# A change to a kernel

A Trainium2 kernel in raw Bass. Each change is traced through the code before it is run; then its result is given, and at the end why.

## The inputs

From the reference program:

~~~python
D_MODEL = 1024
BATCH = 1
SEQ = 128
DEPTH = 2
DEC_BATCH = 1
DEC_SEQ = 256
PAST_LEN = 128
GRID_W = 64
HEAD_DIM = 64
ATTN_HEADS = 8
ATTN_KV_HEADS = 2
ATTN_GROUP = ATTN_HEADS // ATTN_KV_HEADS
DIFF_HEADS = 4
DIFF_QK_DIM = 2 * HEAD_DIM
DIFF_V_DIM = 2 * HEAD_DIM
RWKV_HEADS = 8
RWKV_HEAD_DIM = 64
BRANCH_WIDTH = 512
W_LORA = 64
A_LORA = 64
G_LORA = 128
D_FF = 2816
Q_BLOCK = 128
N_BRANCH = 3
N_MOD = 9
ROPE_THETA = 10000.0
ROPE_AXIS_DIM = HEAD_DIM // 2
DEEPNORM_ALPHA = (2.0 * DEPTH) ** 0.25
DEEPNORM_BETA = (8.0 * DEPTH) ** -0.25
LN_EPS = 1e-5
RMS_EPS = 1e-6
RWKV_GN_EPS = 64e-5
A_Q_W = ATTN_HEADS * HEAD_DIM
A_KV_W = ATTN_KV_HEADS * HEAD_DIM
B_QK_W = DIFF_HEADS * DIFF_QK_DIM
B_V_W = DIFF_HEADS * DIFF_V_DIM
C_IN_W = 3 * BRANCH_WIDTH + 2 * W_LORA + 2 * A_LORA + G_LORA
IN_SPLITS = (N_BRANCH * D_MODEL, A_Q_W, A_KV_W, A_KV_W, B_QK_W, B_QK_W, B_V_W, C_IN_W)
IN_WIDTH = sum(IN_SPLITS)
kernel_name = 'hybrid_flow_prefix_trunk'
~~~

The reference program's inputs, by name, type and shape:

~~~text
x_prompt: float32 [1, 128, 1024]
x_sample: float32 [1, 256, 1024]
cache_attn_k: float32 [1, 2, 2, 128, 64]
cache_attn_v: float32 [1, 2, 2, 128, 64]
cache_diff_k: float32 [1, 2, 4, 128, 128]
cache_diff_v: float32 [1, 2, 4, 128, 128]
state_rwkv: float32 [1, 2, 2, 8, 64, 64]
c: float32 [1, 1024]
c_ctx: float32 [1024]
w_mod: float32 [2, 1024, 9216]
b_mod: float32 [2, 9216]
ln_g: float32 [2, 3, 1024]
ln_b: float32 [2, 3, 1024]
ffn_w_in: float32 [2, 2, 1024, 5632]
ffn_w_out: float32 [2, 2, 2816, 1024]
w_in: float32 [2, 1024, 7296]
qk_norm_g: float32 [2, 2, 64]
diff_lambda: float32 [2, 4, 64]
diff_subln_g: float32 [2, 128]
rwkv_mu: float32 [2, 1920]
rwkv_w0: float32 [2, 2, 512]
rwkv_w2: float32 [2, 2, 64, 512]
rwkv_a0: float32 [2, 2, 512]
rwkv_a2: float32 [2, 2, 64, 512]
rwkv_g2: float32 [2, 128, 512]
rwkv_k_k: float32 [2, 512]
rwkv_k_a: float32 [2, 512]
rwkv_r_k: float32 [2, 8, 64]
rwkv_gn_g: float32 [2, 512]
rwkv_gn_b: float32 [2, 512]
w_up: float32 [2, 3, 512, 1024]
w_out: float32 [2, 1024, 1024]
~~~

## The kernel

This version passes the check below. Parts that the changes do not touch are left out, as marked.

~~~python
import math
from contextlib import ExitStack
import numpy as np
import concourse.bass as bass
from concourse import mybir
ALU = mybir.AluOpType
ACT = mybir.ActivationFunctionType
AX_X = mybir.AxisListType.X
F32 = mybir.dt.float32
F32R = mybir.dt.float32r
D = 1024
KD = D // 128
# ... lines 13 to 33 left out
C_BLOCKS = 15
# ... lines 35 to 38 left out
NQ = TOK // CH
# ... lines 40 to 46 left out
RAW, SPL, LOOK = 3, 4, 2
MODR = 3
NSH = KD // 2
PRE = RAW
PRE_Q = 4
LATE_Q = 15
# ... lines 53 to 118 left out
def plan_layer():
# ... lines 120 to 165 left out
    chunk_no = {k: n for n, k in enumerate(chunks)}
    for g in groups:
        if g[0] in ("rot", "vt", "shift"):
            continue
        last[g] = chunk_no[(g + (2,)) if g[0] == "o" else ("u", g[1], g[2] // 2) if g[0] == "u" else g]
    for m in range(EARLY_PB):
        last[("u", 2, m)] = chunk_no[("u", 2, m // 2)]
    return chunk_no, {k: n for n, k in enumerate(groups)}, last
# ... lines 174 to 189 left out
def mod_schedule():
    quads = N_MOD * KD // 4
    units = 2 * quads
    first, late = 8, 6
    steps = 2 * NF
    inner = units - first - late
    after = [first + -(-inner * (i + 1) // steps) for i in range(steps)]
# ... lines 197 to 199 left out
def build(nc, I, O):
    chunk_no, group_no, group_end = plan_layer()
    units, set_turn, turn_unit = plan_attention()
    chunk_list = list(chunk_no)
# ... lines 204 to 211 left out
    with glob:
        def sb(name, shape, dt=F32, ctx=glob):
            return ctx.enter_context(nc.sbuf_tensor(name, shape, dt))
        def sem(name):
            sems.append(glob.enter_context(nc.semaphore(name)))
            return sems[-1]
# ... lines 218 to 227 left out
        with ExitStack() as same:
            raw = sb("raw", [128, RAW, 1024], ctx=same)
        gr2 = sb("gr2", [128, 2 * NQ, 3, CH])
        xt2 = sb("xt2", [128, 2 * NQ, CH])
        ended = chunk_no[("u", 1, KD // 2 - 1)] % SPL
        assert ended == 0 and chunk_no[("u", 1, 1)] % SPL == 2
# ... lines 234 to 251 left out
        eps, half = lam[:, 8:12], lam[:, 12:12 + 2 * NQ].rearrange("p (d q) -> p d q", d=2)
# ... lines 253 to 274 left out
        with ExitStack() as mix:
            cmix = sb("cmix", [128, C_BLOCKS, TOK], ctx=mix)
# ... lines 277 to 302 left out
            with ExitStack() as ph:
# ... lines 304 to 310 left out
                ar = sb("ar", [128, 2, 2, NQ, 2, CH], ctx=ph)
# ... lines 312 to 321 left out
                sg = sb("sg", [128, 2, TOK], ctx=ph)
                aa = sb("aa", [128, 2, TOK], ctx=ph)
                cs = sb("cs", [128, 2, TOK], ctx=ph)
# ... lines 325 to 339 left out
        raw_in = [sem(f"raw_in{i}") for i in range(RAW)]
# ... lines 341 to 350 left out
        d_ready, sq_ready, sq_used = (sem(n) for n in ("d_ready", "sq_ready", "sq_used"))
        tile_sum, tok_sums, stat_ready, spread_t = (sem(n) for n in ("tile_sum", "tok_sums", "stat_ready", "spread_t"))
        var_ready, std_done, n_ready, x_ready = (sem(n) for n in ("var_ready", "std_done", "n_ready", "x_ready"))
        lam_in, lam_b, lam_dot, lam_exp, lam_done = (sem(n) for n in ("lam_in", "lam_b", "lam_dot", "lam_exp", "lam_done"))
        pads, cin_ready, csum_ready, cmix_ready = (sem(n) for n in ("pads", "cin_ready", "csum_ready", "cmix_ready"))
        qsq_ready, qn_ready = sem("qsq_ready"), sem("qn_ready")
        rms_sums, rms_std, rms_inv, rms_spread = (sem(n) for n in ("rms_sums", "rms_std", "rms_inv", "rms_spread"))
        rot_done, rope_ready, swap_done, swap_ready = (sem(n) for n in ("rot_done", "rope_ready", "swap_done", "swap_ready"))
        cache_in, kt_done, kc_ready = (sem(n) for n in ("cache_in", "kt_done", "kc_ready"))
        vt_done, kout_t, kout_ready, kv_out = (sem(n) for n in ("vt_done", "kout_t", "kout_ready", "kv_out"))
        scored, max_done, exp_done, probs_ready = (sem(n) for n in ("scored", "max_done", "exp_done", "probs_ready"))
        probs_t, probs_t_ready, weighted_done = (sem(n) for n in ("probs_t", "probs_t_ready", "weighted_done"))
        tile_read, branch_hi, branch_ready = (sem(n) for n in ("tile_read", "branch_hi", "branch_ready"))
        sub_sq, sub_done = sem("sub_sq"), sem("sub_done")
        sig_done, gated, merged_done, merged_hi = (sem(n) for n in ("sig_done", "gated", "merged_done", "merged_hi"))
        lora_in, lora_act, vtok_t, vtok_ready = (sem(n) for n in ("lora_in", "lora_act", "vtok_t", "vtok_ready"))
        kk_sq, kk_ms, kk_std, rn_ready, rn_t, kk_ready = (
            sem(n) for n in ("kk_sq", "kk_ms", "kk_std", "rn_ready", "rn_t", "kk_ready"))
        lora_decay, decay_done, lora_rate, rate_done, sg_ready = (
            sem(n) for n in ("lora_decay", "decay_done", "lora_rate", "rate_done", "sg_ready"))
# ... lines 371 to 377 stand in the diff
        state_in, state_t, sp_ready = (sem(n) for n in ("state_in", "state_t", "sp_ready"))
        r_done, r_ready, sa_done, sas_ready = (sem(n) for n in ("r_done", "r_ready", "sa_done", "sas_ready"))
        sn_done, o_done, o_read = (sem(n) for n in ("sn_done", "o_done", "o_read"))
        spo_ready, spo_t, snew_ready, st_out = (sem(n) for n in ("spo_ready", "spo_t", "snew_ready", "st_out"))
        gn_mean, gn_moved, gn_taken, gn_var, gnr_ready, gnr_t, key_part = (
            sem(n) for n in ("gn_mean", "gn_moved", "gn_taken", "gn_var", "gnr_ready", "gnr_t", "key_part"))
        bonus_in, bonus_sum, bonus_read, out_gate, out_done = (
            sem(n) for n in ("bonus_in", "bonus_sum", "bonus_read", "out_gate", "out_done"))
        brc_hi_s, brc_ready = sem("brc_hi_done"), sem("brc_ready")
        init_in, x_in, init_t, init_done, y_t, y_done, y_rest, y_out = (
            sem(n) for n in ("init_in", "x_in", "init_t", "init_done", "y_t", "y_done", "y_rest", "y_out"))
        def linker(eng, chain):
            count = {}
            def done(ins, s):
                count[s.name] = count.get(s.name, 0) + 1
                ins.then_inc(s, 1)
                eng.wait_ge(s, count[s.name])
            def link(ins):
                done(ins, chain)
            def freed(ins, key):
# ... lines 398 to 449 left out
        def pre_chunk(sy, v, i, inside):
            if inside:
                last = max(n for n in range(NCHUNK) if n % RAW == i)
# ... lines 453 to 504 left out
        def pre_high(act, done, i, inside):
            act.wait_ge(raw_in[i], 16 * ((len(range(PRE + i, NCHUNK, RAW)) if inside else 0) + 1))
# ... lines 507 to 574 left out
        with nc.Fori(0, DEPTH, hint_back_edge=True) as l:
# ... lines 576 to 603 left out
            with nc.Block() as block:
                @block.sync
                def _(sy):
# ... lines 607 to 614 left out
                    def load_chunk(key):
                        n = chunk_no[key]
# ... lines 617 to 619 left out
                        if n >= RAW + PRE:
                            sy.wait_ge(lo_done, n - RAW + 1 - PRE)
                        sy.dma_start(raw[:, n % RAW, 0:nk * nc_].rearrange("p (k c) -> p k c", k=nk), src
                                     ).then_inc(raw_in[n % RAW], 16)
# ... lines 624 to 629 left out
                    mid = chunk_no[("c", 0)]
# ... lines 631 to 646 left out
                                 lay("cache_diff_v_l").rearrange("l h p d -> p (l h) d")).then_inc(cache_in, 16)
                    sy.dma_start(t3[0:1, 0:256], lay("diff_lambda").rearrange("l a d -> l (a d)")).then_inc(lam_in, 16)
                    stores = chunk_no[("g", 0, KD - 2)]
                    for n in range(mid + LOOK + 4, stores):
                        load_chunk(chunk_list[n])
                    for n in range(NB + 1):
                        wait_freed(sy, ("vt", n))
                    sy.dma_start(O["new_attn_v_l"][bass.ds(l, 1)].rearrange("l h p d -> p (l h) d"),
                                 va[:, 0, :].rearrange("p (h d) -> p h d", h=2)).then_inc(kv_out, 16)
                    sy.dma_start(O["new_diff_v_l"][bass.ds(l, 1)].rearrange("l h p d -> p (l h) d"),
                                 vb[:, 0, :].rearrange("p (h d) -> p h d", h=4)).then_inc(kv_out, 16)
                    sy.wait_ge(kout_ready, 2)
                    sy.dma_start(O["new_attn_k_l"][bass.ds(l, 1)].rearrange("l h p d -> p (l h) d"),
                                 kst[:, 0, :].rearrange("p (h d) -> p h d", h=2)).then_inc(kv_out, 16)
                    sy.dma_start(O["new_diff_k_l"][bass.ds(l, 1)].rearrange("l h p d -> p (l h) d"),
                                 kst[:, 1:5, :]).then_inc(kv_out, 16)
                    up1, rwk = chunk_no[("u", 1, 0)], chunk_no[("u", 2, 0)]
                    for n in range(stores, up1):
                        load_chunk(chunk_list[n])
                    sy.wait_ge(scored, len(set_turn))
# ... lines 667 to 673 stand in the diff
                    for d in range(2):
# ... lines 675 to 688 stand in the diff
                    for p in range(2 * MODR):
                        pre_load(sy, following, p, True)
                        load_chunk(chunk_list[late + p])
                    for n in range(late + 2 * MODR, NCHUNK):
                        load_chunk(chunk_list[n])
                    for i in range(PRE):
                        pre_chunk(sy, following, i, True)
                    for p in range(2 * MODR, 2 * PRE_Q):
                        pre_load(sy, following, p, True)
                    sy.wait_ge(y_done, 2)
                    sy.dma_start(O["y_prompt"][0], xrows[:, 0, :]).then_inc(y_out, 16)
                    sy.wait_ge(y_done, NCH)
                    sy.wait_ge(y_rest, NCH)
                    sy.dma_start(O["y_sample"][0].rearrange("(c p) d -> p c d", p=128), xrows[:, 1:3, :]).then_inc(y_out, 16)
                    sy.wait_ge(st_out, 32)
                    sy.wait_ge(y_out, 32)
                @block.tensor
                def _(pe):
                    def open_group(key):
                        g = group_no[key]
# ... lines 709 to 712 left out
                    def open_chunk(key):
                        if chunk_no[key] >= PRE:
                            pe.wait_ge(lo_done, chunk_no[key] + 1 - PRE)
                    def weights(key, col):
                        s = chunk_no[key] % SPL
# ... lines 718 to 726 left out
                    def project(key, base=None, step=None, half=None, tile=xm_tile):
                        open_chunk(key)
                        open_group(key)
                        for k in range(KD):
# ... lines 731 to 734 left out
                            if half is not None and k == 4:
                                half()
# ... lines 737 to 755 left out
                    def mod_unit(n):
                        Q, r, i = n // 2, n % 2, n - 2 * PRE_Q
                        late = Q >= LATE_Q
                        pe.wait_ge(mod_in[i % MODR], 16 * (i // MODR + 1))
                        for k in range(4):
                            mm = pe.matmul(pb[2 if late else 1][32 * k:32 * k + 32, :], cond_at(Q - (LATE_Q if late else PRE_Q), 4 * r + k),
# ... lines 762 to 841 left out
                    def up(br, mp, hi, lo, half=None):
                        key = ("u", br, mp)
                        open_chunk(key)
                        for e in range(2):
                            gk = ("u", br, 2 * mp + e)
                            open_group(gk)
                            if half is not None and e == 1:
                                half()
# ... lines 850 to 853 left out
                    def early_up(m, k):
                        pe.wait_ge(lo_done, chunk_no[("u", 2, m // 2)] + 1 - PRE)
# ... lines 856 to 987 left out
                    def filler(key, half):
# ... lines 989 to 993 left out
                        elif key[0] == "u":
                            if key[2] == 0:
                                pe.wait_ge(branch_ready, NB)
                            up(*key[1:], br_hi, br_lo, half)
                        else:
                            project(key, half=half)
# ... lines 1000 to 1022 left out
                    def turn_vtok(j):
                        for q in range(NQ):
                            mm = quads(pb[j][:, q * CH:(q + 1) * CH], cmix[:, 8 + j, q * CH:(q + 1) * CH], id64, True, True)
# ... lines 1026 to 1035 left out
                        if j >= 1:
                            pe.wait_ge(rate_done, 2 * j + 1)
                        expand(acc[1] if j >= 1 else pb[3], rn, 2 * j).then_inc(rn_t, 1)
                    def prepare_decay(j, d):
                        if j == 0:
                            bank = pb[d]
                        else:
                            bank = (acc[3], pb[1])[d]
                            if d == 1 and j >= 2:
                                pe.wait_ge(xt_ready, 2 * (NL + 1) * (j - 1))
                            elif d == 0 and j >= 3:
                                pe.wait_ge(out_done, j - 2)
                        pe.matmul(bank[:, 0:TOK], lora_w[HALVES[d], j * 128:(j + 1) * 128], cmix[HALVES[d], 12, :],
                                  start=True, stop=True).then_inc(lora_decay, 1)
                    def prepare_rate(j, d):
                        if j == 0:
                            pe.wait_ge(decay_done, d + 1)
                        bank = pb[d] if j == 0 else acc[1 - d]
                        pe.matmul(bank[:, 0:TOK], lora_a[HALVES[d], j * 128:(j + 1) * 128], cmix[HALVES[d], 13, :],
                                  start=True, stop=True).then_inc(lora_rate, 1)
                    def gram(j, p):
# ... lines 1057 to 1062 stand in the diff
                            pe.wait_ge(decay_done, 2 * j + 4)
                        elif j == 0:
                            pe.wait_ge(vtok_ready, NB)
                        else:
                            pe.wait_ge(xt_ready, 2 * (NL + 1) * j - 3 + p)
                        for e in range(2):
                            q = (2 * p + e) % NQ
                            for i in range(2):
                                at = e * 4 * CH + i * 2 * CH
                                mm = quads(bank[:, at:at + 2 * CH], (bt, kt)[i][:, d, q * CH:(q + 1) * CH],
                                           ar[:, j % 2, d, q, :, :].rearrange("p a t -> p (a t)"), True, True)
                        mm.then_inc(gram_done, 1)
                    def turn_tok(j, d, i):
                        k = 2 * d + i
                        if k >= 1:
                            pe.wait_ge(tok_ready, 4 * j + k)
                        elif j + 1 < NB:
                            pe.wait_ge(decay_done, 2 * j + 3)
                        else:
                            pe.wait_ge(out_done, j - 1)
                        for q in range(NQ):
# ... lines 1084 to 1149 left out
                    def scan_right(j, i):
# ... lines 1151 to 1155 left out
                        for s, d, q in held:
                            mm = quads(slot(acc[0], s), ar[:, j % 2, d, q, 0, :], sp[:, s, :], False, True)
# ... lines 1158 to 1171 left out
                        for s, d, q in held:
                            quads(slot(acc[2], q), sp[:, s, :], ar[:, j % 2, d, q, 1, :], False, False)
# ... lines 1174 to 1215 left out
                    def tile_gate(j):
                        pe.wait_ge(bonus_read, j + 1)
                        pe.matmul(acc[3][:, 0:TOK], lora_g[:, j * 128:(j + 1) * 128], cmix[:, 14, :], start=True, stop=True
# ... lines 1219 to 1248 left out
                    for j in range(NB):
                        nxt, old = j + 1 < NB, j >= 1
# ... lines 1251 to 1255 left out
                        if old:
                            scan_solve(s, 0)
                            if nxt:
# ... lines 1259 to 1299 left out
                        if nxt:
                            prepare_rate(j + 1, 0)
                            prepare_rate(j + 1, 1)
                        for n in range(2, NL + 1):
                            level_lx0_u1(j, n)
                            level_ut(j, n - 1, 1)
                            if n == 2:
                                if nxt:
# ... lines 1308 to 1363 left out
                def _(act):
                    link, done, freed = linker(act, ach)
                    nsplit = [PRE]
                    def splits_to(n):
                        for c in range(nsplit[0], min(n + 1, NCHUNK)):
                            act.wait_ge(raw_in[c % RAW], 16 * ((c - PRE) // RAW + 1))
                            if c >= SPL:
                                act.wait_ge(chunk_used, c - SPL + 1)
                            w = chunk_len(chunk_list[c])
                            done(act.activation(w_hi[:, c % SPL, 0:w], raw[:, c % RAW, 0:w], ACT.Copy), hi_done)
                            nsplit[0] = c + 1
                    def ahead(key):
                        splits_to(chunk_no[key] + LOOK)
# ... lines 1377 to 1390 left out
                    def ffn(f):
                        splits_to(chunk_no[("a", f, 0)] + LOOK + 1)
# ... lines 1393 to 1416 left out
                    def norm_step(s, keyf, m):
# ... lines 1418 to 1421 left out
                        if m == KD - 1:
                            if s < 2:
                                splits_to(group_end[keyf(m)] + LOOK + 1)
# ... lines 1425 to 1439 left out
                    splits_to(chunk_no[("c", 0)] + LOOK + 1)
# ... lines 1441 to 1475 left out
                    done(act.activation(cmix[:, 12, :], cmix[:, 12, :], ACT.Tanh), lora_act)
                    done(act.activation(cmix[:, 14, :], cmix[:, 14, :], ACT.Sigmoid), lora_act)
# ... lines 1478 to 1501 left out
                    def sub_high(un):
                        k = un["tile"] - NB
                        if k == 0:
                            act.wait_ge(chunk_used, chunk_no[("u", 0, KD // 2 - 1)] + 1)
# ... lines 1506 to 1509 left out
                            copy_turned(units[u - 1])
                        exps(un)
                        sub = u >= 2 and units[u - 2]["last"] and units[u - 2]["tile"] >= NB
                        if sub:
                            sub_root(units[u - 2])
                        for key in fillers[u]:
                            if key[0] not in ("rot", "vt"):
                                ahead(key)
                        if 1 <= u <= NB * NCH:
                            copy_turned(units[u - 1], 1)
                        for key in fillers[u]:
                            if key[0] == "g":
                                take(key)
                        if sub:
                            sub_high(units[u - 2])
                        if u >= 1 and units[u - 1]["last"]:
                            (finish_a if un["tile"] <= NB and units[u - 1]["tile"] < NB else sub_square)(units[u - 1])
                    copy_turned(units[-1])
                    def prepare_decay(g):
                        j, d = g // 2, g % 2
# ... lines 1530 to 1535 stand in the diff
                    def prepare_rate(g):
                        j, d = g // 2, g % 2
                        act.wait_ge(lora_rate, g + 1)
                        if g >= 2:
                            act.wait_ge(ab_ready, g - 1)
                        bank = acc[1 - d] if j >= 1 else pb[d]
                        done(act.activation(aa[:, d, :], bank[:, 0:TOK], ACT.Tanh, scale=0.5,
                                            bias=half_bias[:, 8 + 4 * d + j:9 + 4 * d + j]), rate_done)
                    def key_factor(g):
                        j, d = g // 2, g % 2
                        done(act.activation(kt[:, d, :], aa[:, d, :], ACT.Identity, scale=small[:, 12 + j:13 + j],
                                            bias=small[:, 8 + j:9 + j]), key_part)
                    def prepare_square(j):
                        done(act.activation(ksq[j], cmix[:, 4 + j, :], ACT.Square, scale=par[:, 151 + j:152 + j]), kk_sq)
                    def prepare_roots():
                        act.wait_ge(kk_ms, 1)
                        done(act.activation(rn[:, :, :].rearrange("p c h -> p (c h)"), pb[2][:, 0:2 * NB * NCH], ACT.Sqrt,
                                            bias=eps[:, 3:4]), kk_std)
                    def take_vtok(j):
                        act.wait_ge(vtok_t, j + 1)
                        done(act.activation(vtok[:, j, :, :].rearrange("p q v -> p (q v)"), pb[j][:, 0:TOK], ACT.Copy), vtok_ready)
                    def exp_reads(g):
                        d = g % 2
                        act.wait_ge(z_ready, g + 1)
                        link(act.activation((cs, sg)[d][:, d, :], zi[:, d, :], ACT.Exp, scale=-KAPPA))
                    def exp_writes(g):
                        d = g % 2
                        mine = (sg, cs)[d][:, d, :]
# ... lines 1564 to 1567 left out
                    def exp_halves(g):
                        j, d = g // 2, g % 2
                        done(act.activation(eh[:, j % 2, d, :], half[:, d, :], ACT.Exp, scale=-KAPPA), exps_done)
                    def gram(j, p):
# ... lines 1572 to 1575 left out
                        done(act.activation(lt[:, 2 * p:2 * p + 2, :],
                                            bank[:, :].rearrange("p (u c) -> p u c", u=2)[:, :, 0:CH], ACT.Copy), lt_ready)
# ... lines 1578 to 1618 left out
                    for g in range(2):
                        prepare_decay(g)
                    sub_square(units[-1])
                    ahead(tail[1])
                    take(tail[1])
                    prepare_roots()
                    sub_root(units[-1])
                    ahead(tail[2])
                    for g in range(2):
                        prepare_rate(g)
                    take(tail[2])
                    sub_high(units[-1])
                    act.wait_ge(branch_ready, 2 * NB)
                    for g in range(2):
                        ahead(("u", 1, g))
                        exp_reads(g)
                        exp_writes(g)
                        exp_keys(g)
                        exp_halves(g)
                        take_vtok(2 * g)
                        take_vtok(2 * g + 1)
# ... lines 1640 to 1646 stand in the diff
                        gram(j, 0)
                        if old:
                            scan_right(s, 0)
                        if j >= 2:
                            tile_high(s - 1)
                        gram(j, 1)
                        if old and nxt:
                            prepare_decay(g0)
                        gram(j, 2)
                        if not old:
                            prepare_decay(g0)
                        if nxt:
                            prepare_decay(g1)
                        copy_tok(j, 0, 0)
                        gram(j, 3)
                        if old:
                            scan_right(s, 1)
                        gram(j, 4)
                        copy_tok(j, 0, 1)
                        gram(j, 5)
                        if old:
# ... lines 1668 to 1674 left out
                        if nxt:
                            exp_reads(g0)
                            exp_writes(g0)
                        if old:
                            copy_new(s)
                        if nxt:
                            prepare_rate(g0)
                            prepare_rate(g1)
                        if old:
                            scan_out(s)
                        level_lx(j, 2, 0)
                        if nxt:
                            exp_keys(g0)
                            exp_halves(g0)
                        level_lx(j, 2, 1)
                        if nxt:
                            key_factor(g0)
                        level_lx(j, 3, 0)
                        if nxt:
                            key_factor(g1)
                        level_lx(j, 3, 1)
                        if old:
                            tile_square(s)
                        level_lx(j, 4, 0)
# ... lines 1699 to 1704 stand in the diff
                        if nxt:
                            exp_keys(g1)
                            exp_halves(g1)
                        level_lx(j, 5, 1)
                        if old:
                            tile_std(s)
                        if not nxt:
                            ahead(("u", 1, 3))
                        if old:
                            tile_affine(s)
                    scan_right(NB - 1, 0)
                    tile_high(NB - 2)
                    ahead(("u", 2, 0))
                    scan_right(NB - 1, 1)
                    scan_right(NB - 1, 2)
                    copy_new(NB - 1)
                    scan_right(NB - 1, 3)
                    scan_out(NB - 1)
                    tile_square(NB - 1)
                    tile_std(NB - 1)
# ... lines 1725 to 1749 left out
                def _(pool):
# ... lines 1751 to 1807 left out
                    def mask(j, n, d):
                        if n == 1:
                            pool.wait_ge(lt_ready, 6 * j + 3 * d + 3)
                        at = 2 * NL * j + 2 * (n - 1) + d
                        if at >= 2:
                            pool.wait_ge(tl_done, at - 1)
                        o = CO_LEV + (2 * n + d) * CH
                        u = slice(NQ * d, NQ * d + NQ)
                        done(pool.tensor_tensor(ltm[:, u, :], lt[:, u, :], over(cst[:, o:o + CH], NQ), ALU.mult), ltm_ready)
                    def decay(g):
                        pool.wait_ge(decay_done, g + 1)
                        done(pool.tensor_scalar(sg[:, g % 2, :], sg[:, g % 2, :], 0.5, 0.5, ALU.mult, ALU.add), sg_ready)
                    def rate(g):
                        d = g % 2
                        pool.wait_ge(key_part, g + 1)
                        link(pool.tensor_scalar(aa[:, d, :], aa[:, d, :], 0.5, 0.5, ALU.mult, ALU.add))
                    def keys(g):
                        j, d = g // 2, g % 2
                        pool.wait_ge(key_raw, g + 1)
                        pool.wait_ge(kk_ready, j + 1)
                        if d == 0:
                            if j >= 2:
                                pool.wait_ge(bonus_in, j - 1)
                            link(pool.tensor_scalar(ksum[:, j % 2, :], kt[:, 0, :], 1.0, 0.0, ALU.mult, ALU.add))
# ... lines 1832 to 1837 stand in the diff
                                           ), brc_ready)
                    for g in range(2):
                        decay(g)
                    for g in range(2):
                        rate(g)
                        keys(g)
                    for j in range(NB):
                        nxt, old = j + 1 < NB, j >= 1
                        if nxt:
                            decay(2 * j + 2)
                            decay(2 * j + 3)
                        for n in range(1, NL + 1):
                            mask(j, n, 0)
                            mask(j, n, 1)
                            if n == 3 and nxt:
                                rate(2 * j + 2)
                                rate(2 * j + 3)
                            if n == 4 and nxt:
# ... lines 1856 to 1861 stand in the diff
                    norm_adds(1, lambda m: ("w", m))
                    low(3)
                    affine_x(1)
                    norm_adds(2, lambda m: ("o", 1, m))
                @block.vector
                def _(dve):
                    link, done, freed = linker(dve, dch)
                    nsplit = [PRE]
                    def splits_to(n):
                        for c in range(nsplit[0], min(n + 1, NCHUNK)):
                            dve.wait_ge(hi_done, c + 1 - PRE)
                            w = chunk_len(chunk_list[c])
                            done(dve.tensor_tensor(w_lo[:, c % SPL, 0:w], raw[:, c % RAW, 0:w],
                                              w_hi[:, c % SPL, 0:w].bitcast(F32), ALU.subtract), lo_done)
                            nsplit[0] = c + 1
                    def ahead(key):
                        splits_to(chunk_no[key] + LOOK)
                    def low_tile(base, m):
                        dve.wait_ge(xhi_ready, KD * base + m + 1)
                        dve.tensor_tensor(xm_lo[:, m, :], sq[:, m % 4, :], xm_hi[:, m, :].bitcast(F32), ALU.subtract
                                          ).then_inc(xm_ready, 1)
# ... lines 1883 to 1901 left out
                    def norm_residual(s, key, m):
                        if m == KD - 1 and s < 2:
                            splits_to(group_end[key] + LOOK + 1)
# ... lines 1905 to 1937 left out
                    def ffn(f):
                        splits_to(chunk_no[("a", f, 0)] + LOOK + 1)
# ... lines 1940 to 1969 left out
                    splits_to(chunk_no[("c", 0)] + LOOK + 1)
                    for i in range(C_BLOCKS):
# ... lines 1972 to 1976 left out
                        link(dve.scalar_tensor_tensor(out=cmix[:, i, 0:TP], in0=csum[:, i % 2, 0:TP], scalar=mu,
                                                 in1=cin[:, i % 3, 1:1 + TP], op0=ALU.mult, op1=ALU.add))
                        done(dve.scalar_tensor_tensor(out=cmix[:, i, TP:TOK], in0=csum[:, i % 2, TP + 2:TOK + 2], scalar=mu,
# ... lines 1980 to 2131 left out
                    def prepare_norm(j):
                        dve.wait_ge(rn_t, j + 1)
                        done(dve.scalar_tensor_tensor(out=kk[:, :], in0=cmix[:, 4 + j, :], scalar=par[:, 151 + j:152 + j],
                                                      in1=(acc[1] if j >= 1 else pb[3])[:, 0:TOK], op0=ALU.mult, op1=ALU.mult
                                                      ), kk_ready)
                    def sum_decays(g):
                        d = g % 2
                        dve.wait_ge(sg_ready, g + 1)
                        link(dve.tensor_tensor_scan(cs[:, d, :], cst[:, CO_RST:CO_RST + TOK], sg[:, d, :], 0.0, ALU.mult, ALU.add))
                    def centre_sums(g):
                        d = g % 2
                        link(dve.tensor_scalar(half[:, d, :], chunked(cs[:, d, :])[:, :, CH - 1], 0.5, None, ALU.mult))
                        mid = half[:, d, :].rearrange("p (q o) -> p q o", o=1).to_broadcast([128, NQ, CH])
                        if d == 0:
                            link(dve.tensor_tensor(chunked(zi[:, d, :]), chunked(cs[:, d, :]), mid, ALU.subtract))
                            done(dve.tensor_tensor(sg[:, d, :], zi[:, d, :], sg[:, d, :], ALU.subtract), z_ready)
                        else:
                            link(dve.tensor_tensor(chunked(cs[:, d, :]), mid, chunked(cs[:, d, :]), ALU.subtract))
                            done(dve.tensor_tensor(zi[:, d, :], cs[:, d, :], sg[:, d, :], ALU.add), z_ready)
                    def prepare_keys(g):
                        j, d = g // 2, g % 2
                        dve.wait_ge(key_part, g + 1)
                        done(dve.tensor_tensor(kt[:, d, :], kt[:, d, :], cmix[:, 4 + j, :], ALU.mult), key_raw)
                    def prepare_queries(g, half=None):
                        j, d = g // 2, g % 2
# ... lines 2157 to 2163 stand in the diff
                        dve.wait_ge(exps_done, g + 1)
                        link(dve.tensor_tensor(gg[:, j % 2, d, 0:NQ - 1], eh[:, j % 2, d, 0:NQ - 1], eh[:, j % 2, d, 1:NQ], ALU.mult))
                        link(dve.scalar_tensor_tensor(out=ar[:, j % 2, d, :, 0, :], in0=chunked(kk[:, :]), scalar=-1.0,
                                                      in1=chunked(writes[:, d, :]), op0=ALU.mult, op1=ALU.mult))
                    def prepare_decayed(g):
                        d = g % 2
                        dve.wait_ge(key_ready, g + 1)
                        link(dve.tensor_tensor(bt[:, d, :], aa[:, d, :], zi[:, d, :], ALU.mult))
                        done(dve.tensor_tensor(kt[:, d, :], kt[:, d, :], zi[:, d, :], ALU.mult), ab_ready)
                    def gram(j, p):
                        d, n, bank = p // 3, 6 * j + p, pb[(p + 2) % 4]
                        dve.wait_ge(lt_ready, n + 1)
                        src = bank[:, :].rearrange("p (u c) -> p u c", u=2)[:, :, CH:4 * CH]
                        o = CO_MASK + 3 * CH * d
                        done(dve.tensor_tensor(grs[j % 2][:, 2 * p:2 * p + 2, :, :].rearrange("p u a t -> p u (a t)"), src,
                                               over(cst[:, o:o + 3 * CH], 2), ALU.mult), gram_read)
                    def first_level(j, d):
                        o = CO_LEV + d * CH
                        u = slice(NQ * d, NQ * d + NQ)
                        dve.wait_ge(lt_ready, 6 * j + 3 * d + 3)
                        done(dve.tensor_tensor(xts[j % 2][:, u, :], lt[:, u, :], over(cst[:, o:o + CH], NQ), ALU.mult), xt0_ready)
# ... lines 2185 to 2223 left out
                    def tile_bonus(j):
                        done(dve.scalar_tensor_tensor(out=guc[:, 0, :], in0=cmix[:, j, :], scalar=par[:, 159 + j:160 + j],
# ... lines 2226 to 2230 left out
                    def tile_share(j):
                        dve.wait_ge(bonus_sum, j + 1)
                        done(dve.tensor_tensor(guc[:, 0, :], cmix[:, 8 + j, :], acc[3][:, 0:TOK], ALU.mult), bonus_read)
# ... lines 2234 to 2245 left out
                    ahead(tail[0])
                    sub_read(units[-1])
                    ahead(tail[1])
                    key_roots()
                    sub_norm(units[-1])
                    ahead(tail[2])
                    sum_decays(0)
                    sub_scale(units[-1])
                    prepare_norm(0)
                    sub_low(units[-1])
                    centre_sums(0)
                    sum_decays(1)
                    centre_sums(1)
                    gate_pair(0)
                    prepare_queries(0)
                    gate_pair(1)
                    for g in range(2):
                        prepare_keys(g)
                    prepare_queries(1)
                    for g in range(2):
# ... lines 2266 to 2272 stand in the diff
                        gram(j, 0)
                        gram(j, 1)
                        if old:
                            scan_solve(s, 0)
                        gram(j, 2)
                        if old:
                            scan_state(s, 0)
                        first_level(j, 0)
                        gram(j, 3)
                        if old:
                            tile_bonus(s)
                            scan_solve(s, 1)
                        first_level_done(j, 0)
                        gram(j, 4)
                        if old:
                            scan_state(s, 1)
                        if nxt:
                            sum_decays(g0)
                        gram(j, 5)
                        first_level(j, 1)
                        if old:
                            scan_solve(s, 2)
                        if nxt:
# ... lines 2296 to 2299 left out
                        if nxt:
# ... lines 2301 to 2305 left out
                        if nxt:
# ... lines 2307 to 2310 left out
                        if nxt:
                            prepare_norm(j + 1)
                        add_ut(j, 2, 0)
                        add_u(j, 2, 1)
                        if old:
                            tile_centre(s)
                        add_ut(j, 2, 1)
                        if old:
                            tile_share(s)
                        add_u(j, 3, 0)
                        if nxt:
                            prepare_keys(g0)
                        add_ut(j, 3, 0)
                        add_u(j, 3, 1)
                        if nxt:
                            prepare_keys(g1)
                        add_ut(j, 3, 1)
                        add_u(j, 4, 0)
                        if nxt:
                            prepare_queries(g0, 0)
                        add_ut(j, 4, 0)
# ... lines 2332 to 2337 stand in the diff
                        scan_start(j)
                        add_ut(j, 5, 0)
                        if old:
                            tile_root(s)
                        if nxt:
                            prepare_queries(g1)
                        add_ut(j, 5, 1)
                        if old:
                            tile_norm(s)
                        if nxt:
                            prepare_decayed(g1)
                        if old:
                            tile_out(s)
                    ahead(("u", 1, 3))
                    for i in range(NSTEP):
                        scan_solve(NB - 1, i)
                        if i < NSTEP - 1:
                            scan_state(NB - 1, i)
                        if i == 0:
                            tile_bonus(NB - 1)
                            ahead(("u", 2, 0))
# ... lines 2359 to 2420 left out
~~~

## The check

Each version is built for the chip and then run in the instruction-level simulator with its race detector on. The run must end, and the outputs must be finite and agree with the reference within bounds. A version can fail by a data race, a semaphore race, a deadlock, NaN or inf, wrong values, a read of memory that it has not written, or a refusal by the build. The simulator fills memory that was never written with NaN and refuses most reads of bytes that still belong to an earlier tile. The race detector takes semaphore waits and drains, with what follows from them, as order. Queue order serves between TensorE's matmuls and transposes, except in the row-tile case below; on another engine it does not order a compute instruction's write after an earlier compute instruction's read, whatever the distance. It also counts as data races, when nothing orders them, two engines on one PSUM bank and 32-partition quadrant, reads included; two matmuls from different row tiles of one tiling mode into one bank and quadrant; and two Pool instructions in which different Q7 cores both read or both write the same 16 partitions, the cores being counted from each operand's start partition. A wait on an engine's compute instruction covers its earlier compute instructions. Most reads of SBUF or PSUM bytes last written under another tensor's name are refused, padding included.

## Change 1, to the kernel above

~~~diff
--- before.py
+++ after.py
@@ -371,7 +371,7 @@
         z_ready, exps_done, key_raw, key_ready, ab_ready = (
             sem(n) for n in ("z_ready", "exps_done", "key_raw", "key_ready", "ab_ready"))
         tok_t, tok_ready, gram_done, gram_read = (sem(n) for n in ("tok_t", "tok_ready", "gram_done", "gram_read"))
-        lt_ready = sem("lt_ready")
+        lt_ready, query_ready = sem("lt_ready"), sem("query_ready")
         ltm_ready, xt0_ready, xt_ready, xi_t, xi_ready = (
             sem(n) for n in ("ltm_ready", "xt0_ready", "xt_ready", "xi_t", "xi_ready"))
         tl_done, tl_ready, u_done, ut_done = (sem(n) for n in ("tl_done", "tl_ready", "u_done", "ut_done"))
@@ -667,7 +667,7 @@
                     sy.dma_start(lora_w[:, :], lay("rwkv_w2").rearrange("l s r c -> (l s r) c")).then_inc(lora_in, 16)
                     sy.dma_start(lora_a[:, :], lay("rwkv_a2").rearrange("l s r c -> (l s r) c")).then_inc(lora_in, 16)
                     sy.dma_start(lora_g[:, :], lay("rwkv_g2").rearrange("l r c -> (l r) c")).then_inc(lora_in, 16)
-                    for n in range(up1, rwk + 1):
+                    for n in range(up1, rwk):
                         load_chunk(chunk_list[n])
                     sy.wait_ge(branch_ready, 2 * NB)
                     sy.wait_ge(kv_out, 64)
@@ -675,14 +675,14 @@
                         sy.dma_start(sld[:, d, :, :],
                                      lay("state_rwkv_l")[:, d].rearrange("l (j h) v k -> (l h v) j k", h=2)).then_inc(state_in, 16)
                     sy.wait_ge(o_done, NB - 1)
-                    for n in range(rwk + 1, rwk + 1 + RAW):
+                    for n in range(rwk, rwk + RAW):
                         load_chunk(chunk_list[n])
                     sy.wait_ge(snew_ready, NB)
                     for d in range(2):
                         sy.dma_start(O["new_state_l"][bass.ds(l, 1), d].rearrange("l (j h) v k -> (l h v) j k", h=2),
                                      sld[:, d, :, :]).then_inc(st_out, 16)
                     late = chunk_no[("o", 1, 1, 0)]
-                    for n in range(rwk + 1 + RAW, late):
+                    for n in range(rwk + RAW, late):
                         load_chunk(chunk_list[n])
                     wait_group(sy, ("b", 1, NF - 1))
                     pre_rows(sy, following)
@@ -1057,6 +1057,8 @@
                         d, n, bank = p // 3, 6 * j + p, pb[(p + 2) % 4]
                         if p % 3 == 0:
                             pe.wait_ge(ab_ready, 2 * j + d + 1)
+                            if j >= 1:
+                                pe.wait_ge(query_ready, 2 * (j - 1) + d + 1)
                         if p >= 4:
                             pe.wait_ge(gram_read, n - 3)
                         elif p == 3 and j + 1 < NB:
@@ -1530,6 +1532,8 @@
                         act.wait_ge(lora_decay, g + 1)
                         if g >= 2:
                             act.wait_ge(ab_ready, g - 1)
+                        if g >= 4:
+                            act.wait_ge(query_ready, g - 3)
                         bank = (acc[3], pb[1])[d] if j >= 1 else pb[d]
                         done(act.activation(sg[:, d, :], bank[:, 0:TOK], ACT.Tanh, scale=0.5, bias=half_bias[:, 4 * d + j:4 * d + j + 1]
                                        ), decay_done)
@@ -1640,7 +1644,7 @@
                     act.wait_ge(chunk_used, chunk_no[("u", 1, 1)] + 1)
                     for g in range(2):
                         key_factor(g)
-                    ahead(("u", 1, 2))
+                    splits_to(chunk_no[("u", 1, 3)])
                     for j in range(NB):
                         nxt, old = j + 1 < NB, j >= 1
                         s, g0, g1 = j - 1, 2 * j + 2, 2 * j + 3
@@ -1699,6 +1703,8 @@
                         if nxt:
                             exp_reads(g1)
                         level_lx(j, 4, 1)
+                        if not nxt:
+                            splits_to(chunk_no[("u", 2, 0)])
                         if nxt:
                             exp_writes(g1)
                         level_lx(j, 5, 0)
@@ -1832,6 +1838,12 @@
                         else:
                             link(pool.tensor_tensor(ksum[:, j % 2, :], ksum[:, j % 2, :], kt[:, 1, :], ALU.add))
                         done(pool.tensor_tensor(aa[:, d, :], aa[:, d, :], kk[:, :], ALU.mult), key_ready)
+                    def queries(g):
+                        j, d = g // 2, g % 2
+                        reads = (cs, sg)[d]
+                        pool.wait_ge(exps_done, g + 1)
+                        done(pool.tensor_tensor(ar[:, j % 2, d, :, 1, :], cmix[:, j, :].rearrange("p (q t) -> p q t", q=NQ),
+                                                reads[:, d, :].rearrange("p (q t) -> p q t", q=NQ), ALU.mult), query_ready)
                     def tile_low(j):
                         pool.wait_ge(brc_hi_s, j + 1)
                         done(pool.tensor_tensor(brc_lo[:, j, :], osum[:, :], brc_hi[:, j, :].bitcast(F32), ALU.subtract
@@ -1856,6 +1868,8 @@
                                 keys(2 * j + 2)
                         if nxt:
                             keys(2 * j + 3)
+                            queries(2 * j + 2)
+                            queries(2 * j + 3)
                         if old:
                             tile_low(j - 1)
                     tile_low(NB - 1)
@@ -2157,7 +2171,7 @@
                         reads, writes = ((cs, sg), (sg, cs))[d]
                         if half != 1:
                             scaled_keys(g, j, d, writes)
-                        if half != 0:
+                        if half != 0 and j == 0:
                             link(dve.tensor_tensor(ar[:, j % 2, d, :, 1, :], cmix[:, j, :].rearrange("p (q t) -> p q t", q=NQ),
                                                    chunked(reads[:, d, :]), ALU.mult))
                     def scaled_keys(g, j, d, writes):
@@ -2266,7 +2280,7 @@
                         prepare_decayed(g)
                     gate_pair(2)
                     gate_pair(3)
-                    ahead(("u", 1, 2))
+                    splits_to(chunk_no[("u", 1, 3)])
                     for j in range(NB):
                         nxt, old = j + 1 < NB, j >= 1
                         s, g0, g1 = j - 1, 2 * j + 2, 2 * j + 3
@@ -2332,6 +2346,8 @@
                         add_u(j, 4, 1)
                         if nxt:
                             prepare_queries(g0, 1)
+                        else:
+                            splits_to(chunk_no[("u", 2, 0)])
                         add_ut(j, 4, 1)
                         if nxt:
                             prepare_decayed(g0)
~~~

### Trace

1. Hunks in the diff's order.
- A new semaphore `query_ready`.
- Sync: chunk `rwk` moves from the group loaded before `branch_ready` to the group loaded after `o_done >= NB - 1`.
- PE `gram`: for `j >= 1`, p = 0 and 3 also wait on `query_ready`.
- ACT `prepare_decay`: for `g >= 4`, waits `query_ready >= g - 3` before writing `sg[:, d, :]`.
- ACT: the pre-loop split stops at `("u", 1, 3)`; a split of `("u", 2, 0)` goes in after `level_lx(3, 4, 1)`.
- Pool: new `queries(g)` writes `ar[:, j % 2, d, :, 1, :]` from `cmix[:, j]` and `cs`/`sg`, called after `keys(2 * j + 3)`.
- DVE: that product stays only for `j == 0`; splits move as on ACT.

2. Operands. `ar`, `cs`, `sg` are `sb` tensors of the default F32, and so is `cmix`. All are SBUF, start at partition 0 and span 128 partitions. Both inputs and the output are viewed [128, NQ, CH]. The Trainium skill's GPSIMD page bars Pool from PSUM, and none is touched. Each Q7 core keeps its own 16 partitions, so two Pool instructions do not cross cores here. Legal.

3. Who writes the sources before Pool reads them? For d=0 the read is `cs[:, 0]`, for d=1 `sg[:, 1]`. `exp_reads` writes exactly `(cs, sg)[d][:, d, :]` on ACT with `link`, and `exp_halves(g)` follows it with `done(..., exps_done)`. `pool.wait_ge(exps_done, g + 1)`: g=2 waits 3, g=7 waits 8; `exp_halves` has run for 0 to g by then. `cmix` comes through DVE's `z_ready`, which ACT awaited. Read-after-write closes.

4. Could PE read before Pool has written? `query_ready` rises once for each of g = 2..7. `gram(1, 0)` waits 2*0+0+1 = 1 (g=2); `gram(1, 3)` waits 2 (g=3); `gram(3, 3)` waits 6 (g=7). The added wait precedes the matmuls reading `ar[:, j % 2, d, q, :, :]`. Tile 0 still uses DVE, whose linked write precedes `prepare_decayed` and hence `ab_ready`. The counts match.

5. Could Pool overwrite `ar` while tile j-2 is still being read? In Pool's iteration j, `queries(2j+2)` writes slot (j+1)%2, last used by tile j-1, whose `scan_right` matmuls run in PE's iteration j. ACT's iteration j calls `scan_out(s)` with s = j-1 before `exp_halves(g0)`. So `exps_done` for g0 comes after ACT has taken tile s's output. The body of `scan_out` is left out; it consumes the scan result that those matmuls feed. DVE's write of `ar[..., 0, :]` also starts from `exps_done >= g + 1`, so the same edge carries both halves. For g1 `exp_halves` is later still. In the first trip (j=0) slot 1 has no earlier tile.

6. Now overwrites of what Pool reads. `sg[:, 1]`: ACT's `prepare_decay(g)` overwrites it; the reader is `queries(g-2)`, whose count is g-3. g=5 waits 2 (g=2 and 3 done); g=7 waits 4 (g=5 done). For g=3 the reader is DVE's `prepare_queries(1)`, covered by `ab_ready >= 2`. `cs[:, 0]`: `sum_decays(g)` overwrites it after `sg_ready`, which Pool's `decay(g)` raises in the next iteration, after Pool's own `done` wait for `queries(g-2)`. `exp_reads` comes later again through `z_ready`. These are closed by named waits rather than queue order.

7. Does a cycle form? ACT's `prepare_decay(2j+2)` needs `query_ready` 2j-1, from Pool's iteration j-1. Pool's `queries(2j+2)` needs ACT's iteration-j `exp_halves(g0)`, after `level_lx(j, 2, 0)`; `queries(2j+3)` needs `exp_halves(g1)`, after `level_lx(j, 5, 0)`. Pool's masks for all five levels come before it, so no level waits on `queries`. PE asks for `query_ready` only in tile j+1's gram. `tile_low(j-1)` now waits behind the queries, but those depend on nothing it produces. The visible graph has no loop.

8. Chunks: u1_1 % 4 = 2 and u1_3 % 4 = 0, which agrees with contiguous u1 chunks and `rwk` = u1_3 + 1 at split slot 1. Formerly `ahead(("u", 1, 2))` reached `rwk`; now `("u", 1, 3)` reaches `rwk - 1`. Load `rwk` waits for the low part of `rwk - 3`, `rwk + 2` for that of `rwk - 1`: both are finished before the DVE loop. So all three new loads can go out after `o_done`, and no load waits on a later one. The later range begins at `rwk + RAW`, so no chunk is skipped or doubled.

9. `raw` sits in the closed stack `same`, so `gr2` and `xt2` can share its bytes. The old code filled slots of `rwk + 1..rwk + 3`, the new one `rwk..rwk + 2`: in each case all three slots, behind the same `o_done >= NB - 1`. Before the loop, all chunks to `rwk - 1` are split by ACT and DVE with waits on themselves and on `hi_done`. The overlay is entered and left at the same events.

10. Is `rwk` ready when its splitters ask? ACT splits it in iteration 3 after `scan_out(2)`, with o_done's third tile already on PE's queue ahead. Its `chunk_used` demand is `rwk - 3`, u1_0 used, which the pre-loop wait for u1_1 already exceeds. DVE waits `hi_done` after `add_u(3, 4, 1)`; ACT reached the split after `level_lx(3, 4, 1)`, before level 5. Neither waits on DVE's later work. `ahead(("u", 1, 3))` then continues at `rwk + 1`.

11. One consumer could want `rwk` sooner: `early_up` waits `lo_done >= chunk_no[("u", 2, m // 2)] + 1 - PRE`. Its PE call sites are left out. A call before level 4 of tile 3 would stall PE against DVE's new split, which follows `add_u(3, 4, 1)`. The printed lines show no such call, so this remains the open risk, and no cycle can be shown from it.

12. Weighing: the riskiest new access is Pool's write of `ar[..., 1, :]` over tile j-1, closed by `pool.wait_ge(exps_done, g + 1)` behind ACT's `scan_out(s)`. The source overwrites close on `query_ready` and `sg_ready`. A deadlock through an unseen early `early_up` is the chief residual. The forecast is a pass.

Verdict before the run: it passes the check (chance of passing: 73 in 100).

### Result

The version passed the check.

## Why change 1 passed

A near version deadlocked:

~~~text
DeadlockException: Deadlock detected!
simulate(): machine quiescent with 42 timeline(s) still parked — deadlock:
  core 0 I-1283: parked on SemWait { wait: SyncWait { sync_type: semaphore, id: 228, ant_name: Some("o_done"), wait_mode: sem_ge_imm, wait_value: Some(3), wait_reg: None }, receive_overhead_ns: 0 }
  core 0 I-13021: parked on SemWait { wait: SyncWait { sync_type: semaphore, id: 101, ant_name: Some("raw_in1"), wait_mode: sem_ge_imm, wait_value: Some(704), wait_reg: None }, receive_overhead_ns: 4 }
[cut]
~~~

From that version to this one:

~~~diff
--- before.py
+++ after.py
@@ -1645,5 +1645,5 @@
                     for g in range(2):
                         key_factor(g)
-                    ahead(("u", 1, 2))
+                    splits_to(chunk_no[("u", 1, 3)])
                     for j in range(NB):
                         nxt, old = j + 1 < NB, j >= 1
@@ -1704,4 +1704,6 @@
                             exp_reads(g1)
                         level_lx(j, 4, 1)
+                        if not nxt:
+                            splits_to(chunk_no[("u", 2, 0)])
                         if nxt:
                             exp_writes(g1)
@@ -2279,5 +2281,5 @@
                     gate_pair(2)
                     gate_pair(3)
-                    ahead(("u", 1, 2))
+                    splits_to(chunk_no[("u", 1, 3)])
                     for j in range(NB):
                         nxt, old = j + 1 < NB, j >= 1
@@ -2345,4 +2347,6 @@
                         if nxt:
                             prepare_queries(g0, 1)
+                        else:
+                            splits_to(chunk_no[("u", 2, 0)])
                         add_ut(j, 4, 1)
                         if nxt:
~~~

The easiest break was chunk `rwk`. The change moves its load behind `sy.wait_ge(o_done, NB - 1)`, so no engine may need it until the tile loop has raised `o_done` that far. What keeps this right is that no split before the loop, on ACT or on DVE, goes past `("u", 1, 3)`. That chunk is `rwk - 1`, still loaded early by `range(up1, rwk)`. The split of `rwk` comes in the last tile: on ACT after `level_lx(j, 4, 1)`, on DVE after `add_u(j, 4, 1)` and before `add_ut(j, 4, 1)`.

The near version kept `ahead(("u", 1, 2))`. With `LOOK` = 2 that reaches `rwk`. The message gives `o_done` the wait value 3, so `NB` is 4. `raw_in1` at 704 is 16 * 44; `16 * ((c - PRE) // RAW + 1)` with slot 1 gives c = 133. That is 1 modulo `SPL`, one past `("u", 1, 3)`, whose chunk is 0 modulo 4: it is `rwk`.

I-1283 is therefore Sync holding the load. I-13021 is likely ACT's pre-loop split waiting for it. DVE's split would wait on `hi_done`, so neither engine enters the loop that must raise `o_done`. The cycle follows from the code, and the message shows both of these waits.

The new Pool product is ordered by `exps_done` and `query_ready`.

On a chip. No chip run of this version is shown, and a pass in the simulator leaves that open.

The trace in hindsight. The forecast was right. Steps 8 and 10 decided it: the early split now ends at `rwk - 1`, and the later split has its load. Step 8 noted that the old call "reached `rwk`" but did not draw the conclusion that keeping it with the moved load deadlocks; step 12 ranked the Pool write as riskiest instead.

Step 5 rested on the left-out body of `scan_out`. Step 9 rested on the left-out use of the overlay. Step 10's "already on PE's queue ahead" rested on the left-out increments of `o_done`. The pass settles step 11's doubt: no `early_up` call closes a cycle in this run.

To carry over. When a load is moved behind a semaphore that a loop raises, compute the highest chunk that each look-ahead call before that loop reaches, and check that it is still loaded early.
